# A change to a kernel

A Trainium2 kernel in raw Bass. Each change is traced through the code before it is run; then its result is given, and at the end why.

## The inputs

From the reference program:

~~~python
D_MODEL = 1024
BATCH = 1
SEQ = 512
DEPTH = 1
LRU_WIDTH = 512
LRU_BLOCKS = 8
LRU_BLOCK_DIM = LRU_WIDTH // LRU_BLOCKS
LRU_CONV = 4
LRU_C = 8.0
N_HEADS = 8
HEAD_DIM = 64
ATT_WIDTH = N_HEADS * HEAD_DIM
MIX_WIDTH = LRU_WIDTH + ATT_WIDTH
IN_WIDTH = 2 * LRU_WIDTH + 3 * ATT_WIDTH
MOBA_BLOCK = 256
MOBA_TOPK = 3
Q_CHUNK = 32
D_FF = 3072
FFN_CONV = 3
PLE_DIM = 256
EPS = 1e-6
NEG = -1e30
kernel_name = "hymba_rglru_moba_convffn_ple"
_drawn_inputs = setup_inputs
def setup_inputs(seed: int = 0) -> dict:
    key = jax.random.key(seed)
    ks = jax.random.split(key, 24)
    f32 = jnp.float32
    def nrm(k, shape, scale):
        return jax.random.normal(k, shape, f32) * scale
    def gain(k, shape):
        return 1.0 + 0.05 * jax.random.normal(k, shape, f32)
    u = jax.random.uniform(ks[9], (DEPTH, LRU_WIDTH), f32, 0.9, 0.999)
    a0 = u ** (1.0 / LRU_C)
    lru_lambda = jnp.log(a0) - jnp.log1p(-a0)
    return {
        "x": nrm(ks[0], (BATCH, SEQ, D_MODEL), 1.0),
        "p": nrm(ks[1], (DEPTH, BATCH, SEQ, PLE_DIM), 1.0),
        "ln_mix": gain(ks[2], (DEPTH, D_MODEL)),
        "w_in": nrm(ks[3], (DEPTH, D_MODEL, IN_WIDTH), D_MODEL ** -0.5),
        "conv_w": nrm(ks[4], (DEPTH, LRU_CONV, LRU_WIDTH), LRU_CONV ** -0.5),
        "conv_b": nrm(ks[5], (DEPTH, LRU_WIDTH), 0.01),
        "gate_a_w": nrm(ks[6], (DEPTH, LRU_BLOCKS, LRU_BLOCK_DIM, LRU_BLOCK_DIM), LRU_BLOCK_DIM ** -0.5),
        "gate_a_b": nrm(ks[7], (DEPTH, LRU_WIDTH), 0.01),
        "gate_x_w": nrm(ks[8], (DEPTH, LRU_BLOCKS, LRU_BLOCK_DIM, LRU_BLOCK_DIM), LRU_BLOCK_DIM ** -0.5),
        "gate_x_b": nrm(ks[10], (DEPTH, LRU_WIDTH), 0.01),
        "lru_lambda": lru_lambda,
        "q_gain": gain(ks[11], (DEPTH, HEAD_DIM)),
        "k_gain": gain(ks[12], (DEPTH, HEAD_DIM)),
        "w_out": nrm(ks[13], (DEPTH, MIX_WIDTH, D_MODEL), MIX_WIDTH ** -0.5),
        "ln_ffn": gain(ks[14], (DEPTH, D_MODEL)),
        "w_up": nrm(ks[15], (DEPTH, D_MODEL, 2 * D_FF), D_MODEL ** -0.5),
        "ffn_conv_w": nrm(ks[16], (DEPTH, FFN_CONV, D_FF), FFN_CONV ** -0.5),
        "ffn_conv_b": nrm(ks[17], (DEPTH, D_FF), 0.01),
        "w_down": nrm(ks[18], (DEPTH, D_FF, D_MODEL), D_FF ** -0.5),
        "ln_ple": gain(ks[19], (DEPTH, D_MODEL)),
        "w_ple_gate": nrm(ks[20], (DEPTH, D_MODEL, D_MODEL), D_MODEL ** -0.5),
        "w_ple_proj": nrm(ks[21], (DEPTH, PLE_DIM, D_MODEL), PLE_DIM ** -0.5),
    }
def setup_inputs(seed=0):
    import zlib
    import numpy as np
    out = dict(_drawn_inputs(seed))
    spreads = {}
    factors = {'gate_a_b': 64.0,
     'gate_x_b': 60.922,
     'q_gain': 6.474,
     'k_gain': 7.162,
     'ffn_conv_b': 8.0,
     'ln_ple': 7.356,
     'conv_b': 2.798}
    for name, (base, spread) in spreads.items():
        noise = np.random.default_rng([zlib.crc32(name.encode()), seed]).standard_normal(out[name].shape)
        drawn = base * np.exp(spread * noise) if base else spread * noise
        out[name] = __import__('jax').numpy.asarray(drawn.astype(out[name].dtype))
    for name, factor in factors.items():
        out[name] = (out[name] * factor).astype(out[name].dtype)
    return out
~~~

## The kernel

This version passes the check below. Parts that the changes do not touch are left out, as marked.

~~~python
from contextlib import ExitStack
import concourse.bass as bass
from concourse import mybir
F32 = mybir.dt.float32
F32R = mybir.dt.float32r
I32 = mybir.dt.int32
ALU = mybir.AluOpType
ACT = mybir.ActivationFunctionType
AX = mybir.AxisListType
P = 128
T = 512
TT = T // P
D = 1024
KD = D // P
LRU = 512
LT = LRU // P
HEADS = 8
DH = 64
PAIRS = HEADS // 2
FF = 3072
FT = FF // P
PLE = 256
EPS = 1e-6
NEG = -1e30
RING = 4
CW = 1024
KB = 1024
C_XL = 0
C_GL = C_XL + LT
C_Q = C_GL + LT
C_K = C_Q + 4
C_V = C_K + 4
C_OL = C_V + 4
C_OA = C_OL + 4
C_UP = C_OA + 4
C_DN = C_UP + 2 * FT
C_PP = C_DN + 3 * KD
C_PG = C_PP + 2
N_CHUNKS = C_PG + 8
V_LN_MIX, V_CONV_W, V_CONV_B, V_BA, V_BX, V_LAM = 0, 8, 24, 28, 32, 36
V_LN_FFN, V_LN_PLE, V_QG, V_KG, NA = 40, 48, 56, 57, 58
V_FCW, V_FCB, NB = 58, 58 + 3 * FT, 4 * FT
NV = NA + NB
SCORES = ([((0, 3, 4, 0), (1, 3, 5, 0)), ((0, 1, 6, 0),)],
          [((0, 2, 4, 0), (1, 2, 5, 0)), ((0, 0, 4, 384), (1, 0, 5, 384)), ((1, 1, 6, 0),)])
STEPS = 2 * PAIRS
V_ORDER = (3, 0, 1, 2)
TURNED = [(0, 0, 512, (0,)), (512, 1, 512, (1, 3)), (1024, 2, 256, (2,))]
PV_BANK = 7
TEND = 0
FILL_BANK = [3, 7, 3, 3, 3, 3, 3, 3]
OA_BANK = [3, 4, 5, 6, 0, 1, 2, 7]
S_OFF = {3: 0, 2: 512, 0: 896, 1: 1024}
PT_OFF = {0: 0, 1: 512, 3: 896, 2: 1024}
S_COLS = 1280
def slope(h):
    return 2.0 ** (-8.0 * (h + 1) / HEADS)
def build(nc, x, x_t, p_t, lead_in, weights, vectors, gates, out):
    with ExitStack() as ctx:
        arena = 203 * KB
        base = [nc.sbuf_base + 31 & ~31]
        def at(name, shape, offset, dt=F32):
            return nc.alloc_sbuf_tensor_at(name, shape, dt, offset=base[0] + offset)
        def sem(name):
            return ctx.enter_context(nc.semaphore(name))
# ... lines 66 to 69 left out
        uhi = at("uhi", [P, KD, T], 64 * KB, F32R)
        ulo = at("ulo", [P, KD, T], 80 * KB, F32R)
        BIG = 96 * KB
# ... lines 73 to 85 left out
        qkThi = [at("qThi", [P, PAIRS, T], BIG + 76 * KB, F32R), at("kThi", [P, PAIRS, T], BIG + 84 * KB, F32R)]
        qkTlo = [at("qTlo", [P, PAIRS, T], 207 * KB, F32R), at("kTlo", [P, PAIRS, T], BIG, F32R)]
# ... lines 88 to 97 left out
        TMP = 192 * KB
# ... lines 99 to 115 left out
        pThi = at("pThi", [P, 2, T], 211 * KB, F32R)
        pTlo = at("pTlo", [P, 2, T], 215 * KB, F32R)
        ss1, rstd1 = (small[:, 4 * i:4 * i + 4] for i in range(2))
        z4, az4, e4, w4, s4, q4, h4 = (small[:, 16 + 4 * i:20 + 4 * i] for i in range(7))
        lam4 = vec[:, V_LAM:V_LAM + LT]
        spe4 = at("spe4", [P, LT], C0 + 2304)
        hb8 = at("hb8", [P, 2 * LT], C0 + 2336)
        assert C0 + 2400 + 160 <= 207 * KB and base[0] + 219 * KB <= nc.sbuf_usable_end
        def parts(st):
            return [part for group in SCORES[st % 2] for part in group]
        def parts_upto(st):
            return sum(len(parts(i)) for i in range(st))
        bank = [ctx.enter_context(nc.psum_tensor(f"bank{i}", [P, 512], F32)) for i in range(8)]
        mbank = [bank[i] for i in (3, 4, 0, 1, 2, 5, 6, 7)]
        slab_in = [sem(f"slab_in{k}") for k in range(KD)]
        raw_in = [sem(f"raw_in{s}") for s in range(RING)]
        w_hi, w_lo = sem("w_hi"), sem("w_lo")
        chunk_done = sem("chunk_done")
        x_in = [sem(f"x_in{j}") for j in range(TT)]
# ... lines 135 to 138 left out
        sp_step, sp_ok = sem("sp_step"), sem("sp_ok")
# ... lines 140 to 142 left out
        diag_ok, bc_done, rbc_ok = sem("diag_ok"), sem("bc_done"), sem("rbc_ok")
        lx_ok = sem("lx_ok")
        xs_ok, tap_ok, conv_step, gs_ok, gelu_ok = (sem(n) for n in ("xs_ok", "tap_ok", "conv_step", "gs_ok", "gelu_ok"))
        gw_hi, gw_lo, xc_hi, xc_lo = sem("gw_hi"), sem("gw_lo"), sem("xc_hi"), sem("xc_lo")
        gates_done, r_ok, i_ok, tanh_ok, sqrt_ok = (sem(n) for n in ("gates_done", "r_ok", "i_ok", "tanh_ok", "sqrt_ok"))
        den_ok, lru_step, y_ok, y_hi, y_lo = (sem(n) for n in ("den_ok", "lru_step", "y_ok", "y_hi", "y_lo"))
        sq_ok, red_ok, qk_step, qk_ms, qk_std, qk_norm_ok = (
            sem(n) for n in ("sq_ok", "red_ok", "qk_step", "qk_ms", "qk_std", "qk_norm_ok"))
        qk_t, qkT_hi, qkT_lo = sem("qk_t"), sem("qkT_hi"), sem("qkT_lo")
        v_hi, v_lo, qg_ok = sem("v_hi"), sem("v_lo"), sem("qg_ok")
        s_done, logit_ok, exp_ok, rinv_ok, prob_ok, top_ok = (
            sem(n) for n in ("s_done", "logit_ok", "exp_ok", "rinv_ok", "prob_ok", "top_ok"))
        pt_done, prT_hi, prT_lo, pv_done = (sem(n) for n in ("pt_done", "prT_hi", "prT_lo", "pv_done"))
        pv_moved, att_ok, att_hi, att_lo = (sem(n) for n in ("pv_moved", "att_ok", "att_hi", "att_lo"))
        half_done = sem("half_done")
        part_ok = sem("part_ok")
        res_add = sem("res_add")
        sqr, acc_ok, sos_done = sem("sqr"), sem("acc_ok"), sem("sos_done")
        g_out, f_tap, f_conv, f_gelu, v_out, f_prod, act_hi, act_lo = (
# ... lines 162 to 168 left out
            def load(c, s):
                if isinstance(c, int) and c < 2 * RING:
                    sp.wait_ge(half_lo, 2 * (c - RING) + 3)
                else:
                    sp.wait_ge(w_lo, c - (2 * RING - 1))
                sp.dma_start(raw[s][:, :], weights[bass.ds(c * P, P), :]).then_inc(raw_in[s], 16)
            def load_slab(k):
                sp.dma_start(res[:, k, :], x_t[:, k, :]).then_inc(slab_in[k], 16)
            def load_x(j):
                sp.dma_start(xtok[:, j, :], x[j * P:(j + 1) * P, :]).then_inc(x_in[j], 16)
            def load_half(k):
                half_cols = slice((k % 2) * LRU, (k % 2 + 1) * LRU)
                sp.dma_start(raw[k // 2][:, half_cols], weights[(k // 2) * P:(k // 2 + 1) * P, half_cols]).then_inc(half_in[k], 16)
# ... lines 182 to 225 left out
        def _(pool):
            nc.gpsimd.memset(ident[:, :], 0.0).then_inc(pool_step, 1)
            pool.wait_ge(pool_step, 1)
            nc.gpsimd.affine_select(out=ident[:, :], in_=ident[:, :], compare_op=ALU.not_equal, fill=1.0, base=0,
                                    pattern=[[-1, P]], channel_multiplier=1).then_inc(ident_ok, 1)
            nc.gpsimd.memset(ones[:, :], 1.0).then_inc(ident_ok, 1)
            nc.gpsimd.iota(iota[:, :], pattern=[[1, T]], base=-(T - P), channel_multiplier=-1).then_inc(pool_step, 1)
            pool.wait_ge(pool_step, 2)
            nc.gpsimd.tensor_copy(dist[:, :], iota[:, :]).then_inc(pool_step, 1)
            pool.wait_ge(pool_step, 3)
            nc.gpsimd.affine_select(out=dist[:, :], in_=dist[:, :], compare_op=ALU.is_ge, fill=NEG, base=T - P,
                                    pattern=[[-1, T]], channel_multiplier=1).then_inc(dist_ok, 1)
            def lo_part(c, s):
                pool.wait_ge(w_hi, c - (RING - 1))
                nc.gpsimd.tensor_tensor(wlo[s][:, 0:CW // 2], raw[s][:, 0:CW // 2], whi[s][:, 0:CW // 2].bitcast(F32), ALU.subtract)
                nc.gpsimd.tensor_tensor(wlo[s][:, CW // 2:CW], raw[s][:, CW // 2:CW], whi[s][:, CW // 2:CW].bitcast(F32),
                                        ALU.subtract).then_inc(w_lo, 1)
            for n in range(KD + 1):
                k = max(n - 1, 0)
                w = slice(n * 2 * P, (n + 1) * 2 * P) if n < 2 else slice((k % 2) * LRU, (k % 2 + 1) * LRU)
                pool.wait_ge(half_hi, n + 1)
                nc.gpsimd.tensor_tensor(wlo[k // 2][:, w], raw[k // 2][:, w] if n else lead[:, KD:KD + 2 * P],
                                        whi[k // 2][:, w].bitcast(F32), ALU.subtract).then_inc(half_lo, 1)
            for c in range(RING, 2 * RING):
                lo_part(c, c % RING)
            pool.wait_ge(gw_hi, 1)
            nc.gpsimd.tensor_tensor(gwlo[:, :, :, :], gw[:, :, :, :], gwhi[:, :, :, :].bitcast(F32), ALU.subtract).then_inc(gw_lo, 1)
            with pool.Fori(2, C_OA // RING) as i:
                for s in range(RING):
                    lo_part(s + i * RING, s)
            def att_split(pair):
                pool.wait_ge(att_ok, 2 * pair + 2)
                pool.wait_ge(att_hi, pair + 1)
                nc.gpsimd.tensor_tensor(mixlo[:, LT + pair, :], tmp[:, 3, :], mixhi[:, LT + pair, :].bitcast(F32),
                                        ALU.subtract).then_inc(att_lo, 1)
            def both_parts(c, s):
                pool.wait_ge(raw_in[s], 16 * (c // RING))
                pool.wait_ge(chunk_done, c - (RING - 1))
                nc.gpsimd.tensor_copy(whi[s][:, :], raw[s][:, :]).then_inc(w_hi, 1)
                lo_part(c, s)
            both_parts(C_OA, 0)
            both_parts(C_OA + 1, 1)
            att_split(0)
            both_parts(C_OA + 2, 2)
            att_split(1)
            both_parts(C_OA + 3, 3)
            att_split(2)
            with pool.Fori(C_UP // RING, N_CHUNKS // RING) as i:
                for s in range(RING):
                    lo_part(s + i * RING, s)
            for c in range(N_CHUNKS // RING * RING, N_CHUNKS):
                lo_part(c, c % RING)
        @block.scalar
        def _(act):
            act.dma_start(lead[:, :], lead_in[:, :]).then_inc(half_in[0], 16)
            def hi_part(c, s, use_done=True):
                act.wait_ge(raw_in[s], (c - s) * (16 // RING) if not isinstance(c, int) else 16 * (c // RING))
                if use_done:
                    act.wait_ge(chunk_done, c - (RING - 1))
                nc.scalar.activation(whi[s][:, :], raw[s][:, :], ACT.Copy).then_inc(w_hi, 1)
            def square_x(j):
                act.wait_ge(x_in[j], 16)
                if j:
                    act.wait_ge(row_sq, j - 1)
                nc.scalar.activation(junk[0][:, :], xtok[:, j, :], ACT.Square, accum_out=ss1[:, j:j + 1]).then_inc(row_sq, 1)
            def norm_x(c):
                act.wait_ge(slab_in[c], 16)
                nc.scalar.activation(uhi[:, c, :], res[:, c, :], ACT.Copy,
                                     scale=lead[:, c:c + 1]).then_inc(u_hi, 1)
            def hi_half(k):
                h = slice((k % 2) * LRU, (k % 2 + 1) * LRU)
                act.wait_ge(half_in[k], 16)
                nc.scalar.activation(whi[k // 2][:, h], raw[k // 2][:, h], ACT.Copy).then_inc(half_hi, 1)
# ... lines 299 to 303 left out
            for k in range(1, KD):
                norm_x(k)
                hi_half(k)
                if k == 4:
                    act.wait_ge(sp_step, 1)
                    nc.scalar.activation(e4, az4, ACT.Exp, scale=-1.0).then_inc(exp_lam, 1)
                    square_x(0)
            square_x(2)
# ... lines 312 to 320 left out
            def tap(m):
                act.wait_ge(xs_ok, m + 1)
                nc.scalar.activation(bank[m][:, :], lq[:, m, :], ACT.Identity,
                                     bias=vec[:, V_CONV_B + m:V_CONV_B + m + 1],
                                     scale=vec[:, V_CONV_W + 3 * LT + m:V_CONV_W + 3 * LT + m + 1]).then_inc(tap_ok, 1)
            def keep_conv(m):
                act.wait_ge(conv_step, 3 * (m + 1))
                if m < 2:
                    nc.scalar.activation(xchi[:, m, :], bank[m][:, :], ACT.Copy).then_inc(xc_hi, 1)
                nc.scalar.activation(lx[:, m, :], bank[m][:, :], ACT.Copy).then_inc(lx_ok, 1)
            def hi_conv(m):
                act.wait_ge(lx_ok, m + 1)
                act.wait_ge(gates_done, m - 1)
                nc.scalar.activation(xchi[:, m % 2, :], lx[:, m, :], ACT.Copy).then_inc(xc_hi, 1)
# ... lines 335 to 353 left out
            for m in range(LT):
# ... lines 355 to 363 left out
                act.wait_ge(exp_ok_lru, m + 1)
                nc.scalar.activation(lt[:, m, :], lt[:, m, :], ACT.Tanh, bias=sp4[:, m:m + 1], scale=sp4[:, m:m + 1]).then_inc(tanh_ok, 1)
                hi_part(12 + m, m)
            def qk_squares(w):
                act.wait_ge(rstd_ok, 1)
                act.wait_ge(chunk_done, C_Q + 4 * (w + 1))
                for j in range(TT):
                    if w:
                        act.wait_ge(red_ok, j + 1)
                    nc.scalar.activation(tmp[:, j, :], bank[4 * w + j][:, :], ACT.Square, scale=rstd1[:, j:j + 1]).then_inc(sq_ok, 1)
            def qk_sqrt(w):
                act.wait_ge(qk_ms, w + 1)
                nc.scalar.activation(ssq[:, w, :], ssq[:, w, :], ACT.Sqrt).then_inc(qk_std, 1)
            def qk_turned(w):
                if w == 0:
                    act.wait_ge(qg_ok, HEADS)
                for r in range(PAIRS):
                    act.wait_ge(qk_t, PAIRS * w + r + 1)
                    gain = qg4[:, r:r + 1] if w == 0 else vec[:, V_KG:V_KG + 1]
                    nc.scalar.activation(qkThi[w][:, r, :], bank[4 * w + r][:, :], ACT.Copy, scale=gain).then_inc(qkT_hi, 1)
            qk_squares(0)
            for m in range(LT):
                act.wait_ge(den_ok, m + 1)
                nc.scalar.activation(lt[:, m, :], lt[:, m, :], ACT.Sqrt, scale=0.25).then_inc(sqrt_ok, 1)
            qk_sqrt(0)
            hi_part(16, 0)
# ... lines 390 to 393 left out
            qk_squares(1)
            qk_sqrt(1)
            for m in range(LT):
                act.wait_ge(y_ok, m + 1)
                nc.scalar.activation(mixhi[:, m, :], lq[:, m, :], ACT.Copy).then_inc(y_hi, 1)
            hi_part(20, 0)
            hi_part(21, 1)
            qk_turned(1)
            hi_part(22, 2)
            hi_part(23, 3)
            def exps(st):
                for n, (e, i, _, _) in enumerate(parts(st)):
                    v = prob[(2 * (st // 2) + e) % 4][:, S_OFF[i]:S_OFF[i] + (i + 1) * P]
                    act.wait_ge(logit_ok, parts_upto(st) + n + 1)
                    nc.scalar.activation(v, v, ACT.Exp, bias=sm[:, st % 2, n:n + 1], scale=-1.0,
                                         accum_out=sm[:, st % 2, 10 + n:11 + n]).then_inc(exp_ok, 1)
            def top_scale(st):
                act.wait_ge(rinv_ok, st + 1)
                for n, (e, i, _, _) in enumerate(parts(st)):
                    if i >= TT - 2:
                        v = prob[(2 * (st // 2) + e) % 4][:, S_OFF[i]:S_OFF[i] + (i + 1) * P]
                        nc.scalar.activation(v, v, ACT.Copy, scale=sm[:, st % 2, 15 + n:16 + n]).then_inc(top_ok, 1)
            act.wait_ge(chunk_done, C_V + 4)
            for j in V_ORDER:
                nc.scalar.activation(vs[:, j, :, 0:DH], bank[j][:, :].rearrange("p (h d) -> p h d", d=DH), ACT.Copy,
                                     scale=rstd1[:, j:j + 1]).then_inc(v_hi, 1)
            def move_values(h):
                act.wait_ge(pv_done, h + 1)
                if h:
                    act.wait_ge(att_ok, h)
                to, of = DH * (h % 2), DH * (1 - h % 2)
                nc.scalar.activation(tmp[to:to + DH, 2, :], bank[PV_BANK][of:of + DH, :], ACT.Copy).then_inc(pv_moved, 1)
            def hi_att(pair):
                act.wait_ge(att_ok, 2 * pair + 2)
                nc.scalar.activation(mixhi[:, LT + pair, :], tmp[:, 3, :], ACT.Copy).then_inc(att_hi, 1)
            exps(0)
# ... lines 430 to 432 left out
            for h in range(HEADS):
                for part, (c0, b, w, _) in enumerate(TURNED):
                    act.wait_ge(pt_done, 3 * h + part + 1)
                    if h >= 2 and part == 0:
                        act.wait_ge(pv_done, h - 1)
                    nc.scalar.activation(prThi[h % 2][:, c0:c0 + w], bank[b][:, 0:w], ACT.Copy).then_inc(prT_hi, 1)
                if h:
                    move_values(h - 1)
# ... lines 441 to 448 left out
            def norm_hi(m):
                act.wait_ge(res_add, m + 1)
                nc.scalar.activation(uhi[:, m, :], res[:, m, :], ACT.Copy,
                                     scale=vec[:, m + V_LN_FFN:m + V_LN_FFN + 1]).then_inc(u_hi, 1)
            def square(m):
                if m >= 4:
                    act.wait_ge(acc_ok, m - 3)
                nc.scalar.activation(tmp[:, m % 4, :], res[:, m, :], ACT.Square).then_inc(sqr, 1)
# ... lines 457 to 501 left out
            def keep_pp(n):
                for t in range(TT):
                    if t < TT - 1:
                        act.wait_ge(pp_done, 3 * n + t + 1)
                    else:
                        act.wait_ge(chunk_done, C_PP + n + 1)
                    nc.scalar.activation(pp[:, 4 * n + t, :], mbank[4 * n + t][:, :], ACT.Copy).then_inc(pp_ok, 1)
            def sigmoid(n, m, c):
                act.wait_ge(gate_ok, n + 1)
                nc.scalar.activation(sg[:, m, c], sg[:, m, c], ACT.Sigmoid).then_inc(sig_ok, 1)
# ... lines 512 to 524 left out
        def _(dve):
            V = nc.vector
            def split_u(m, n, gain):
                dve.wait_ge(u_hi, n + 1)
                V.scalar_tensor_tensor(ulo[:, m, :], res[:, m, :],
                                       lead[:, m:m + 1] if gain == V_LN_MIX else vec[:, m + gain:m + gain + 1], uhi[:, m, :].bitcast(F32),
                                       ALU.mult, ALU.subtract).then_inc(u_lo, 1)
# ... lines 532 to 542 left out
            def step(ins):
                ins.then_inc(sp_step, 1)
                steps[0] += 1
                dve.wait_ge(sp_step, steps[0])
# ... lines 547 to 572 left out
            def conv(m):
                dve.wait_ge(tap_ok, m + 1)
                for k in range(1, 4):
                    w = V_CONV_W + (3 - k) * LT + m
                    V.scalar_tensor_tensor(bank[m][:, k:T], lq[:, m, 0:T - k], vec[:, w:w + 1], bank[m][:, k:T],
                                           ALU.mult, ALU.add).then_inc(conv_step, 1)
                    dve.wait_ge(conv_step, 3 * m + k)
            def scale_x(m):
                if m < LT - 1:
                    dve.wait_ge(xl_done, m + 1)
                else:
                    dve.wait_ge(chunk_done, LT)
                V.tensor_tensor(lq[:, m, :], bank[m][:, :], rbc[:, :], ALU.mult).then_inc(xs_ok, 1)
            def lo_conv(m):
                dve.wait_ge(xc_hi, m + 1)
                if m < 2:
                    dve.wait_ge(lx_ok, m + 1)
                V.tensor_tensor(xclo[:, m % 2, :], bank[m][:, :] if m < 2 else lx[:, m, :], xchi[:, m % 2, :].bitcast(F32),
                                ALU.subtract).then_inc(xc_lo, 1)
            def scale_g(m):
                dve.wait_ge(chunk_done, C_GL + m + 1)
                V.tensor_tensor(lg[:, m, :], bank[4 + m][:, :], rbc[:, :], ALU.mult).then_inc(gs_ok, 1)
# ... lines 595 to 610 left out
            def lru_next(ins):
                ins.then_inc(lru_step, 1)
                n_step[0] += 1
                dve.wait_ge(lru_step, n_step[0])
            def den(m):
                dve.wait_ge(i_ok, m + 1)
                dve.wait_ge(lx_ok, m + 1)
                lru_next(V.scalar_tensor_tensor(li[:, m, :], li[:, m, :], 1.0, lx[:, m, :], ALU.add, ALU.mult))
                dve.wait_ge(tanh_ok, m + 1)
                V.scalar_tensor_tensor(lx[:, m, :], lq[:, m, :], 1.0, lt[:, m, :], ALU.add, ALU.mult).then_inc(den_ok, 1)
                dve.wait_ge(den_ok, m + 1)
                lru_next(V.tensor_scalar(lx[:, m, :], lx[:, m, :], -1.0, 1.0, ALU.mult, ALU.add))
            def scan(m):
                dve.wait_ge(sqrt_ok, m + 1)
                lru_next(V.scalar_tensor_tensor(lt[:, m, :], lq[:, m, :], 1.0, lt[:, m, :], ALU.add, ALU.mult))
                lru_next(V.memset(lt[:, m, 0:1], 0.5))
                lru_next(V.tensor_tensor(li[:, m, :], li[:, m, :], lt[:, m, :], ALU.mult))
                lru_next(V.tensor_tensor_scan(lt[:, m, :], lx[:, m, :], li[:, m, :], 0.0, ALU.mult, ALU.add))
                dve.wait_ge(gelu_ok, m + 1)
                V.tensor_tensor(lq[:, m, :], lt[:, m, :], lg[:, m, :], ALU.mult).then_inc(y_ok, 1)
            def y_split(m):
                dve.wait_ge(y_hi, m + 1)
                V.tensor_tensor(mixlo[:, m, :], lq[:, m, :], mixhi[:, m, :].bitcast(F32), ALU.subtract).then_inc(y_lo, 1)
            def qk_sums(w):
                for j in range(TT):
                    dve.wait_ge(sq_ok, TT * w + j + 1)
                    V.tensor_reduce(ssq[:, w, j * HEADS:(j + 1) * HEADS], tmp[:, j, :].rearrange("p (h d) -> p h d", d=DH),
                                    AX.X, ALU.add).then_inc(red_ok, 1)
                dve.wait_ge(red_ok, TT * (w + 1))
                V.tensor_scalar(ssq[:, w, :], ssq[:, w, :], 1.0 / DH, EPS, ALU.mult, ALU.add).then_inc(qk_ms, 1)
            def qk_scale(w):
                dve.wait_ge(qk_std, w + 1)
                V.reciprocal(ssq[:, w, :], ssq[:, w, :]).then_inc(qk_step, 1)
                dve.wait_ge(qk_step, 2 * w + 1)
                v = ssq[:, w, :].rearrange("p (j h) -> p j h", h=HEADS)
                V.tensor_tensor(v, v, rstd1.unsqueeze(2).to_broadcast([P, TT, HEADS]), ALU.mult).then_inc(qk_step, 1)
                dve.wait_ge(qk_step, 2 * w + 2)
                for j in range(TT):
                    r = ssq[:, w, j * HEADS:(j + 1) * HEADS].unsqueeze(2).to_broadcast([P, HEADS, DH])
                    V.tensor_tensor(qk_tok[w][:, j, :].rearrange("p (h d) -> p h d", d=DH),
                                    bank[4 * w + j][:, :].rearrange("p (h d) -> p h d", d=DH), r, ALU.mult).then_inc(qk_norm_ok, 1)
            def qk_split(w):
                for r in range(PAIRS):
                    dve.wait_ge(qkT_hi, PAIRS * w + r + 1)
                    gain = qg4[:, r:r + 1] if w == 0 else vec[:, V_KG:V_KG + 1]
                    V.scalar_tensor_tensor(qkTlo[w][:, r, :], bank[4 * w + r][:, :], gain,
                                           qkThi[w][:, r, :].bitcast(F32), ALU.mult, ALU.subtract).then_inc(qkT_lo, 1)
# ... lines 658 to 678 left out
            def logits(st):
                if st == 0:
                    dve.wait_ge(dist_ok, 1)
                    dve.wait_ge(qk_norm_ok, 2 * TT)
                    dve.wait_ge(qk_t, 2 * PAIRS)
                p = st // 2
                dve.wait_ge(s_done, st + 1)
                if p >= 2:
                    dve.wait_ge(pt_done, 3 * (2 * p - 2))
                for n, (e, i, b, c0) in enumerate(parts(st)):
                    w = (i + 1) * P
                    V.tensor_tensor_reduce(prob[(2 * p + e) % 4][:, S_OFF[i]:S_OFF[i] + w], bank[b][:, c0:c0 + w],
                                           dist[:, (TT - 1 - i) * P:T], -slope(2 * p + e), -3.0 * NEG, ALU.add, ALU.min,
                                           sm[:, st % 2, n:n + 1]).then_inc(logit_ok, 1)
            def normalise(st):
                dve.wait_ge(exp_ok, parts_upto(st + 1))
                k = len(parts(st))
                V.reciprocal(sm[:, st % 2, 15:15 + k], sm[:, st % 2, 10:10 + k]).then_inc(rinv_ok, 1)
                dve.wait_ge(rinv_ok, st + 1)
                for n, (e, i, _, _) in enumerate(parts(st)):
                    if i >= TT - 2:
                        continue
                    v = prob[(2 * (st // 2) + e) % 4][:, S_OFF[i]:S_OFF[i] + (i + 1) * P]
                    V.tensor_scalar(v, v, sm[:, st % 2, 15 + n:16 + n], None, ALU.mult).then_inc(prob_ok, 1)
            def add_lru(m):
                if m % 2:
                    dve.wait_ge(chunk_done, C_OL + m // 2 + 1)
                else:
                    dve.wait_ge(half_done, m // 2 + 1)
                V.tensor_tensor(res[:, m, :], res[:, m, :], bank[FILL_BANK[m]][:, :], ALU.add).then_inc(part_ok, 1)
            def v_split(n):
                j = V_ORDER[n]
                dve.wait_ge(v_hi, n + 1)
                V.scalar_tensor_tensor(vs[:, j, :, DH:2 * DH], bank[j][:, :].rearrange("p (h d) -> p h d", d=DH), rstd1[:, j:j + 1],
                                       vs[:, j, :, 0:DH].bitcast(F32), ALU.mult, ALU.subtract).then_inc(v_lo, 1)
            v_split(0)
            logits(0)
            for n in range(1, TT):
                v_split(n)
            add_lru(0)
            normalise(0)
            logits(1)
            add_lru(1)
            normalise(1)
            def att_split(pair):
                dve.wait_ge(att_ok, 2 * pair + 2)
                dve.wait_ge(att_hi, pair + 1)
                V.tensor_tensor(mixlo[:, LT + pair, :], tmp[:, 3, :], mixhi[:, LT + pair, :].bitcast(F32),
                                ALU.subtract).then_inc(att_lo, 1)
            def add_values(h):
                dve.wait_ge(pv_moved, h + 1)
                if h % 2 == 0 and h:
                    dve.wait_ge(att_lo, h // 2)
                r = slice(DH * (h % 2), DH * (h % 2 + 1))
                V.tensor_tensor(tmp[r, 3, :], bank[PV_BANK][r, :], tmp[r, 2, :], ALU.add).then_inc(att_ok, 1)
            for h in range(HEADS):
# ... lines 735 to 738 left out
                for part, (c0, b, w, _) in enumerate(TURNED):
                    dve.wait_ge(prT_hi, 3 * h + part + 1)
                    V.tensor_tensor(prTlo[h % 2][:, c0:c0 + w], bank[b][:, 0:w], prThi[h % 2][:, c0:c0 + w].bitcast(F32),
                                    ALU.subtract).then_inc(prT_lo, 1)
# ... lines 743 to 748 left out
            def add_square(m):
                dve.wait_ge(sqr, m + 1)
                if m == 0:
                    V.tensor_copy(acc[:, :], tmp[:, 0, :]).then_inc(acc_ok, 1)
                else:
                    dve.wait_ge(acc_ok, m)
                    V.tensor_tensor(acc[:, :], acc[:, :], tmp[:, m % 4, :], ALU.add).then_inc(acc_ok, 1)
# ... lines 756 to 795 left out
            def down(i, m):
                dve.wait_ge(chunk_done, i * 12 + (C_DN + 3 * m + 3))
                V.tensor_tensor(res[:, i * 4 + m, :], res[:, i * 4 + m, :], mbank[4 + m][:, :], ALU.add).then_inc(res_add, 1)
                dve.wait_ge(u_hi, i * 4 + (2 * KD + m + 1))
                V.scalar_tensor_tensor(ulo[:, i * 4 + m, :], res[:, i * 4 + m, :], vec[:, bass.ds(i * 4 + (V_LN_PLE + m), 1)],
                                       uhi[:, i * 4 + m, :].bitcast(F32), ALU.mult, ALU.subtract).then_inc(u_lo, 1)
                dve.wait_ge(sqr, i * 4 + (KD + m + 1))
                dve.wait_ge(acc_ok, i * 4 + (KD + m))
                V.tensor_tensor(acc[:, :], acc[:, :], tmp[:, 2 + m % 2, :], ALU.add).then_inc(acc_ok, 1)
# ... lines 805 to 818 left out
            def finish(n, m, c, source):
                V.tensor_tensor(sg[:, m, c], source, rbc[:, c], ALU.mult).then_inc(gate_ok, 1)
                dve.wait_ge(pp_ok, m + 1)
                dve.wait_ge(sig_ok, n + 1)
                V.tensor_tensor(sg[:, m, c], sg[:, m, c], pp[:, m, c], ALU.mult).then_inc(mul_ok, 1)
                dve.wait_ge(mul_ok, n + 1)
                V.tensor_tensor(fin[:, m, c], sg[:, m, c], res[:, m, c], ALU.add).then_inc(fin_ok, 1)
            for m in range(KD - 1):
                dve.wait_ge(chunk_done, C_PG + m + 1)
                finish(m, m, slice(0, T), mbank[m][:, :])
            for half in range(2):
                dve.wait_ge(last_done, half + 1)
                finish(KD - 1 + half, KD - 1, slice(half * (T // 2), (half + 1) * (T // 2)), mbank[7 * (1 - half)][:, 0:T // 2])
        @block.tensor
        def _(pe):
            mm = nc.tensor.matmul
            def three(o, ahi, alo, bhi, blo, start, stop):
                mm(o, ahi, bhi, start=start, stop=False)
                mm(o, ahi, blo, start=False, stop=False)
                return mm(o, alo, bhi, start=False, stop=stop)
            def channels(c, s, o, vhi, vlo, k0, n_k, start, stop, w0=0, done=True, before=None):
                pe.wait_ge(w_lo, c - (RING - 1))
                for k in range(n_k):
                    if before:
                        before(k)
                    w = slice((w0 + k) * P, (w0 + k + 1) * P)
                    last = three(o, whi[s][:, w], wlo[s][:, w], vhi[:, k0 + k, :], vlo[:, k0 + k, :],
                                 start and k == 0, stop and k == n_k - 1)
                if done:
                    last.then_inc(chunk_done, 1)
            def tokens(c, s, o, vhi, vlo, k0, start, stop, rows=None):
                pe.wait_ge(w_lo, c - (RING - 1))
                for j in range(TT):
                    for k in range(2):
                        t, w = slice(j * P, (j + 1) * P), slice(k * T, (k + 1) * T)
                        last = three(o[j][:, :], vhi[:, k0 + k, t], vlo[:, k0 + k, t], whi[s][:, w], wlo[s][:, w],
                                     start and k == 0, stop and k == 1)
                    if j == TT - 1:
                        last.then_inc(chunk_done, 1)
                    elif rows:
                        last.then_inc(rows, 1)
            def x_lru(k):
                s = k // 2
                w = [slice((k % 2) * LRU + m * P, (k % 2) * LRU + (m + 1) * P) for m in range(LT)]
                pe.wait_ge(u_hi, k + 1)
                pe.wait_ge(half_hi, k + 2 if k else 1)
                for m in range(LT):
                    if k == 0 and m == 2:
# ... lines 867 to 869 left out
                for m in range(LT):
                    mm(bank[m][:, :], whi[s][:, w[m]], ulo[:, k, :], start=False, stop=False)
                pe.wait_ge(half_lo, k + 2 if k else 1)
                for m in range(LT):
                    if k == 0 and m == 2:
                        pe.wait_ge(half_lo, 2)
                    last = mm(bank[m][:, :], wlo[s][:, w[m]], uhi[:, k, :], start=False, stop=False)
                if k % 2:
                    last.then_inc(chunk_done, 1)
            def x_lru_last(m):
                for k in (KD - 2, KD - 1):
                    if m == 0:
                        pe.wait_ge(u_lo, k + 1)
                        pe.wait_ge(half_lo, k + 2)
                    w = slice((k % 2) * LRU + m * P, (k % 2) * LRU + (m + 1) * P)
                    last = three(bank[m][:, :], whi[3][:, w], wlo[3][:, w], uhi[:, k, :], ulo[:, k, :], False, k == KD - 1)
                last.then_inc(xl_done if m < LT - 1 else chunk_done, 1)
            def row_scale():
                pe.wait_ge(ident_ok, 2)
                pe.wait_ge(diag_ok, TT)
                mm(bank[7][:, :], ones[:, :], tmp[:, 3, :], start=True, stop=True).then_inc(bc_done, 1)
            pe.wait_ge(ident_ok, 1)
            for n in range(14):
# ... lines 893 to 895 left out
            for m in range(LT):
                x_lru_last(m)
            before = {0: lambda k: row_scale() if k == 4 else None, 3: lambda k: pe.wait_ge(rbc_ok, 1) if k == 0 else None}
            for m in range(LT):
                channels(C_GL + m, m, bank[4 + m][:, :], uhi, ulo, 0, KD, True, True, before=before.get(m))
            pe.wait_ge(gw_lo, 1)
            for s in range(4):
# ... lines 903 to 906 left out
                for g in range(2):
                    last = three(bank[4 + 2 * (s % 2) + g][:, :], gwhi[:, g, s, :], gwlo[:, g, s, :],
                                 xchi[:, s % 2, :], xclo[:, s % 2, :], True, True)
                last.then_inc(gates_done, 1)
                if s == 0:
                    pe.wait_ge(lx_ok, LT)
                    pe.wait_ge(xc_lo, 2)
                tokens(C_Q + s, s, bank[0:4], uhi, ulo, 2 * s, s == 0, s == 3)
            def turn(w):
                pe.wait_ge(qk_norm_ok, TT * (w + 1))
                for r in range(PAIRS):
                    for j in range(TT):
                        last = nc.tensor.transpose(bank[4 * w + r][:, j * P:(j + 1) * P],
                                                   qk_tok[w][:, j, r * P:(r + 1) * P], ident[:, :])
                    last.then_inc(qk_t, 1)
            pe.wait_ge(i_ok, LT)
            for s in range(4):
                tokens(C_K + s, s, bank[4:8], uhi, ulo, 2 * s, s == 0, s == 3)
                if s == 2:
                    turn(0)
            pe.wait_ge(qkT_lo, PAIRS)
            for s in range(4):
                tokens(C_V + s, s, bank[0:4], uhi, ulo, 2 * s, s == 0, s == 3)
                if s == 2:
                    turn(1)
            def scores(st):
                p = st // 2
                if st:
                    pe.wait_ge(logit_ok, parts_upto(st))
                    pe.wait_ge(qkT_lo, PAIRS + p + 1)
                for group in SCORES[st % 2]:
                    for term in range(3):
                        for e, i, b, c0 in group:
                            if st == 0 and term == 0:
                                pe.wait_ge(qkT_lo, PAIRS + b - 3)
                            r, w = slice(DH * e, DH * (e + 1)), (i + 1) * P
                            q = (qkThi, qkTlo, qkThi)[term][0][r, p, i * P:w]
                            k = (qkThi, qkThi, qkTlo)[term][1][r, p, 0:w]
                            last = mm(bank[b][:, c0:c0 + w], q, k, start=term == 0, stop=term == 2)
                last.then_inc(s_done, 1)
            def turn_probs(h):
                pe.wait_ge(prob_ok, 4 * (h // 2 + 1))
                pe.wait_ge(top_ok, 4 * (h // 2 + 1))
                if h:
                    pe.wait_ge(prT_lo, 3 * h)
                for c0, b, _, key_tiles in TURNED:
                    for kt in key_tiles:
                        for i in range(kt, TT):
                            src = prob[h % 4][:, S_OFF[i] + kt * P:S_OFF[i] + (kt + 1) * P]
                            at_ = PT_OFF[kt] - c0 + (i - kt) * P
                            last = nc.tensor.transpose(bank[b][:, at_:at_ + P], src, ident[:, :])
                    last.then_inc(pt_done, 1)
            def values(h):
                pe.wait_ge(prT_lo, 3 * (h + 1))
                if h:
                    pe.wait_ge(att_ok, h)
                else:
                    pe.wait_ge(part_ok, 2)
                for kt in range(TT):
                    w = T - kt * P
                    v = vs[:, kt, h, :]
                    for n, src in enumerate((prThi[h % 2], prTlo[h % 2])):
                        last = mm(bank[PV_BANK][:, kt * P:T], v, src[:, PT_OFF[kt]:PT_OFF[kt] + w],
                                  start=kt == 0 and n == 0, stop=kt == TT - 1 and n == 1)
                last.then_inc(pv_done, 1)
            def out_lru(h):
                c, s = C_OL + h // 2, h // 2
                pe.wait_ge(w_lo, c - (RING - 1))
                pe.wait_ge(y_lo, LT)
                pe.wait_ge(v_lo, 1)
                if h == 1:
                    pe.wait_ge(qkT_lo, 2 * PAIRS)
                if h >= 2:
                    pe.wait_ge(part_ok, h if h > 2 else 1)
                for k in range(LT):
                    w = slice(k * 2 * P + (h % 2) * P, k * 2 * P + (h % 2 + 1) * P)
                    last = three(bank[FILL_BANK[h]][:, :], whi[s][:, w], wlo[s][:, w], mixhi[:, k, :], mixlo[:, k, :],
                                 k == 0, k == LT - 1)
                last.then_inc((half_done, chunk_done)[h % 2], 1)
            def out_att(s, tiles):
                pe.wait_ge(w_lo, C_OA + s - (RING - 1))
                for k, half in sorted(((k, half) for k in tiles for half in range(2)), key=lambda o: (o[0] // 2, o[1])):
                    if k == 0 and (s, half) in ((0, 0), (0, 1), (2, 0), (3, 0)):
                        pe.wait_ge(*{(0, 0): (part_ok, KD), (0, 1): (logit_ok, 4 * HEADS), (2, 0): (prT_lo, 3 * HEADS),
                                     (3, 0): (att_ok, HEADS)}[s, half])
                    pe.wait_ge(att_lo, k + 1)
                    w = slice(k * 2 * P + half * P, k * 2 * P + (half + 1) * P)
                    last = three(bank[OA_BANK[2 * s + half]][:, :], whi[s][:, w], wlo[s][:, w],
                                 mixhi[:, LT + k, :], mixlo[:, LT + k, :], k == 0, k == PAIRS - 1)
                if tiles[-1] == PAIRS - 1:
                    last.then_inc(chunk_done, 1)
            for st in range(3):
                scores(st)
                out_lru(st)
            pe.wait_ge(v_lo, TT)
            for h in range(HEADS):
                turn_probs(h)
# ... lines 1004 to 1031 left out
            def channel_sum(k):
                if k == 2:
                    pe.wait_ge(acc_ok, KD)
                    mm(mbank[7][:, :], ones[:, :], acc[:, :], start=True, stop=True).then_inc(sos_done, 1)
# ... lines 1036 to 1057 left out
            def project(n):
                s = (C_PP + n) % RING
                pe.wait_ge(w_lo, C_PP + n - (RING - 1))
                for t in range(TT):
                    if n:
                        pe.wait_ge(res_add, 2 * KD - 3 + t)
                    for k in range(2):
                        w = slice(k * T + t * P, k * T + (t + 1) * P)
                        last = three(mbank[4 * n + t][:, :], whi[s][:, w], wlo[s][:, w], pThi[:, k, :], pTlo[:, k, :],
                                     k == 0, k == 1)
                    last.then_inc(pp_done if t < TT - 1 else chunk_done, 1)
# ... lines 1069 to 1072 left out
            def gate_first(k):
                pe.wait_ge(u_lo, 2 * KD + k + 1)
            def channel_sum_3(k):
                if k == 0:
                    pe.wait_ge(acc_ok, 2 * KD)
                    pe.wait_ge(pp_ok, KD)
                    mm(mbank[7][:, :], ones[:, :], acc[:, :], start=True, stop=True).then_inc(sos_done, 1)
# ... lines 1080 to 1095 left out
def kernel(**inputs):
# ... lines 1097 to 1101 left out
    def chunk(w, r0, nk, c0, width):
        return w[r0:r0 + nk * P, c0:c0 + width].reshape(nk, P, width).transpose(1, 0, 2).reshape(P, nk * width)
    def columns(v):
        return v.reshape(-1, P).T
# ... lines 1106 to 1127 left out
    for name, v in packed.items():
        v = np.ascontiguousarray(v)
        arrays[f"in_{name}"] = v
        args.append(nc.dram_tensor(f"in_{name}", list(v.shape), mybir.dt.from_np(v.dtype), kind="ExternalInput").ap())
    out = nc.dram_tensor("out", [P, KD, T], F32, kind="ExternalOutput").ap()
# ... lines 1133 to 1136 left out
~~~

## The check

Each version is built for the chip and then run in the instruction-level simulator with its race detector on. The run must end, and the outputs must be finite and agree with the reference within bounds. A version can fail by a data race, a semaphore race, a deadlock, NaN or inf, wrong values, a read of memory that it has not written, or a refusal by the build. The simulator fills memory that was never written with NaN and refuses most reads of bytes that still belong to an earlier tile. The race detector takes semaphore waits and drains, with what follows from them, as order. Queue order serves between TensorE's matmuls and transposes, except in the row-tile case below; on another engine it does not order a compute instruction's write after an earlier compute instruction's read, whatever the distance. It also counts as data races, when nothing orders them, two engines on one PSUM bank and 32-partition quadrant, reads included; two matmuls from different row tiles of one tiling mode into one bank and quadrant; and two Pool instructions in which different Q7 cores both read or both write the same 16 partitions, the cores being counted from each operand's start partition. A wait on an engine's compute instruction covers its earlier compute instructions. Most reads of SBUF or PSUM bytes last written under another tensor's name are refused, padding included.

## Change 1, to the kernel above

~~~diff
--- before.py
+++ after.py
@@ -41,14 +41,14 @@
 V_LN_FFN, V_LN_PLE, V_QG, V_KG, NA = 40, 48, 56, 57, 58
 V_FCW, V_FCB, NB = 58, 58 + 3 * FT, 4 * FT
 NV = NA + NB
-SCORES = ([((0, 3, 4, 0), (1, 3, 5, 0)), ((0, 1, 6, 0),)],
-          [((0, 2, 4, 0), (1, 2, 5, 0)), ((0, 0, 4, 384), (1, 0, 5, 384)), ((1, 1, 6, 0),)])
+SCORES = ([((0, 3, 4, 0), (1, 3, 5, 0)), ((0, 1, 6, 0), (1, 1, 2, 256))],
+          [((0, 2, 4, 0), (1, 2, 5, 0)), ((0, 0, 4, 384), (1, 0, 5, 384))])
 STEPS = 2 * PAIRS
-V_ORDER = (3, 0, 1, 2)
+V_ORDER = (2, 0, 1, 3)
 TURNED = [(0, 0, 512, (0,)), (512, 1, 512, (1, 3)), (1024, 2, 256, (2,))]
 PV_BANK = 7
 TEND = 0
-FILL_BANK = [3, 7, 3, 3, 3, 3, 3, 3]
+FILL_BANK = [0, 7, 3, 3, 3, 3, 3, 3]
 OA_BANK = [3, 4, 5, 6, 0, 1, 2, 7]
 S_OFF = {3: 0, 2: 512, 0: 896, 1: 1024}
 PT_OFF = {0: 0, 1: 512, 3: 896, 2: 1024}
@@ -149,7 +149,7 @@
         sq_ok, red_ok, qk_step, qk_ms, qk_std, qk_norm_ok = (
             sem(n) for n in ("sq_ok", "red_ok", "qk_step", "qk_ms", "qk_std", "qk_norm_ok"))
         qk_t, qkT_hi, qkT_lo = sem("qk_t"), sem("qkT_hi"), sem("qkT_lo")
-        v_hi, v_lo, qg_ok = sem("v_hi"), sem("v_lo"), sem("qg_ok")
+        v_rows, v_hi, v_lo, qg_ok = sem("v_rows"), sem("v_hi"), sem("v_lo"), sem("qg_ok")
         s_done, logit_ok, exp_ok, rinv_ok, prob_ok, top_ok = (
             sem(n) for n in ("s_done", "logit_ok", "exp_ok", "rinv_ok", "prob_ok", "top_ok"))
         pt_done, prT_hi, prT_lo, pv_done = (sem(n) for n in ("pt_done", "prT_hi", "prT_lo", "pv_done"))
@@ -263,11 +263,15 @@
                 pool.wait_ge(chunk_done, c - (RING - 1))
                 nc.gpsimd.tensor_copy(whi[s][:, :], raw[s][:, :]).then_inc(w_hi, 1)
                 lo_part(c, s)
+            pool.wait_ge(prob_ok, 4)
             both_parts(C_OA, 0)
+            pool.wait_ge(prob_ok, 6)
             both_parts(C_OA + 1, 1)
             att_split(0)
+            pool.wait_ge(prob_ok, 10)
             both_parts(C_OA + 2, 2)
             att_split(1)
+            pool.wait_ge(prob_ok, 14)
             both_parts(C_OA + 3, 3)
             att_split(2)
             with pool.Fori(C_UP // RING, N_CHUNKS // RING) as i:
@@ -400,7 +404,8 @@
             hi_part(21, 1)
             qk_turned(1)
             hi_part(22, 2)
-            hi_part(23, 3)
+            act.wait_ge(sp_ok, 3)
+            nc.scalar.activation(e4, az4, ACT.Exp, scale=-1.0)
             def exps(st):
                 for n, (e, i, _, _) in enumerate(parts(st)):
                     v = prob[(2 * (st // 2) + e) % 4][:, S_OFF[i]:S_OFF[i] + (i + 1) * P]
@@ -413,10 +418,14 @@
                     if i >= TT - 2:
                         v = prob[(2 * (st // 2) + e) % 4][:, S_OFF[i]:S_OFF[i] + (i + 1) * P]
                         nc.scalar.activation(v, v, ACT.Copy, scale=sm[:, st % 2, 15 + n:16 + n]).then_inc(top_ok, 1)
-            act.wait_ge(chunk_done, C_V + 4)
-            for j in V_ORDER:
+            for n, j in enumerate(V_ORDER):
+                if n < TT - 1:
+                    act.wait_ge(v_rows, n + 1)
+                else:
+                    act.wait_ge(chunk_done, C_V + 4)
                 nc.scalar.activation(vs[:, j, :, 0:DH], bank[j][:, :].rearrange("p (h d) -> p h d", d=DH), ACT.Copy,
                                      scale=rstd1[:, j:j + 1]).then_inc(v_hi, 1)
+            hi_part(23, 3)
             def move_values(h):
                 act.wait_ge(pv_done, h + 1)
                 if h:
@@ -711,10 +720,10 @@
                 dve.wait_ge(v_hi, n + 1)
                 V.scalar_tensor_tensor(vs[:, j, :, DH:2 * DH], bank[j][:, :].rearrange("p (h d) -> p h d", d=DH), rstd1[:, j:j + 1],
                                        vs[:, j, :, 0:DH].bitcast(F32), ALU.mult, ALU.subtract).then_inc(v_lo, 1)
-            v_split(0)
+            for n in range(TT - 1):
+                v_split(n)
             logits(0)
-            for n in range(1, TT):
-                v_split(n)
+            v_split(TT - 1)
             add_lru(0)
             normalise(0)
             logits(1)
@@ -846,14 +855,14 @@
                                  start and k == 0, stop and k == n_k - 1)
                 if done:
                     last.then_inc(chunk_done, 1)
-            def tokens(c, s, o, vhi, vlo, k0, start, stop, rows=None):
+            def tokens(c, s, o, vhi, vlo, k0, start, stop, rows=None, order=range(TT)):
                 pe.wait_ge(w_lo, c - (RING - 1))
-                for j in range(TT):
+                for j in order:
                     for k in range(2):
                         t, w = slice(j * P, (j + 1) * P), slice(k * T, (k + 1) * T)
                         last = three(o[j][:, :], vhi[:, k0 + k, t], vlo[:, k0 + k, t], whi[s][:, w], wlo[s][:, w],
                                      start and k == 0, stop and k == 1)
-                    if j == TT - 1:
+                    if j == order[-1]:
                         last.then_inc(chunk_done, 1)
                     elif rows:
                         last.then_inc(rows, 1)
@@ -926,7 +935,7 @@
                     turn(0)
             pe.wait_ge(qkT_lo, PAIRS)
             for s in range(4):
-                tokens(C_V + s, s, bank[0:4], uhi, ulo, 2 * s, s == 0, s == 3)
+                tokens(C_V + s, s, bank[0:4], uhi, ulo, 2 * s, s == 0, s == 3, *((v_rows, V_ORDER) if s == 3 else ()))
                 if s == 2:
                     turn(1)
             def scores(st):
@@ -937,8 +946,10 @@
                 for group in SCORES[st % 2]:
                     for term in range(3):
                         for e, i, b, c0 in group:
-                            if st == 0 and term == 0:
+                            if st == 0 and term == 0 and b > 2:
                                 pe.wait_ge(qkT_lo, PAIRS + b - 3)
+                            elif st == 0 and term == 0:
+                                pe.wait_ge(v_lo, 1)
                             r, w = slice(DH * e, DH * (e + 1)), (i + 1) * P
                             q = (qkThi, qkTlo, qkThi)[term][0][r, p, i * P:w]
                             k = (qkThi, qkThi, qkTlo)[term][1][r, p, 0:w]
@@ -949,6 +960,8 @@
                 pe.wait_ge(top_ok, 4 * (h // 2 + 1))
                 if h:
                     pe.wait_ge(prT_lo, 3 * h)
+                else:
+                    pe.wait_ge(part_ok, 1)
                 for c0, b, _, key_tiles in TURNED:
                     for kt in key_tiles:
                         for i in range(kt, TT):
@@ -973,11 +986,14 @@
                 c, s = C_OL + h // 2, h // 2
                 pe.wait_ge(w_lo, c - (RING - 1))
                 pe.wait_ge(y_lo, LT)
-                pe.wait_ge(v_lo, 1)
-                if h == 1:
+                if h == 0:
+                    pe.wait_ge(v_lo, 2)
+                elif h == 1:
                     pe.wait_ge(qkT_lo, 2 * PAIRS)
-                if h >= 2:
-                    pe.wait_ge(part_ok, h if h > 2 else 1)
+                elif h == 2:
+                    pe.wait_ge(v_lo, TT)
+                else:
+                    pe.wait_ge(part_ok, h)
                 for k in range(LT):
                     w = slice(k * 2 * P + (h % 2) * P, k * 2 * P + (h % 2 + 1) * P)
                     last = three(bank[FILL_BANK[h]][:, :], whi[s][:, w], wlo[s][:, w], mixhi[:, k, :], mixlo[:, k, :],
~~~

### Trace

1. The diff in order.
   - `SCORES`: each step now has four parts. Even steps gain `(1, 1, 2, 256)`, which is bank 2, columns 256 to 511. Odd steps lose `(1, 1, 6, 0)`.
   - `V_ORDER` becomes (2, 0, 1, 3), and `FILL_BANK[0]` goes from 3 to 0.
   - New semaphore `v_rows`.
   - Pool: four added waits on `prob_ok` (4, 6, 10, 14) before the `both_parts` calls.
   - Scalar: an `Exp` from `az4` into `e4` after `sp_ok` 3, the V copies wait on `v_rows`, and `hi_part(23, 3)` moves behind them.
   - Vector: three `v_split` calls precede `logits(0)`.
   - Tensor: `tokens` takes `order`, `scores(0)` waits on `v_lo` for bank 2, `turn_probs(0)` waits on `part_ok` 1, and the `out_lru` waits change.

2. Do the part counts still agree? `parts_upto` gives 0, 4, 8, 12, 16, ..., 32, where the old split was 3 and 5. `out_att` waits for `(logit_ok, 4 * HEADS)`, which is 32, still the total. In `normalise`, parts with i below 2 number two on an even step and two on an odd step, so `prob_ok` is 2(st+1). `top_ok` gains two per step. `turn_probs(h)` asks for 4(h//2+1) of each, which is both steps of the pair. The columns of `sm` used are 0..3, 10..13 and 15..18, inside the old five-part ranges. Counts agree.

3. Does V arrive in the order its readers expect? With s == 3, `tokens` gets `v_rows, V_ORDER`. Banks 2, 0 and 1 raise `v_rows` to 1, 2, 3, and bank 3, as `order[-1]`, raises `chunk_done` to 20. Scalar waits 1, 2, 3, then `C_V + 4` = 20, in the same order. Each `v_split(n)` waits on `v_hi` n+1. The tensor engine is then writing another bank. Closed by `act.wait_ge(v_rows, n + 1)`.

4. Are banks 0, 3 and 7 free for the fills? `out_lru(0)` writes bank 0 after `v_lo` 2, which covers both readers of banks 2 and 0. `add_lru(0)` reads it and posts `part_ok` 1, and `turn_probs(0)` waits for that before transposing into bank 0. `out_lru(1)` still waits for `qkT_lo` 8 on bank 7. `out_lru(2)` writes bank 3 after `v_lo` 4, the last V bank. Later fills wait on `part_ok` h. Closed.

5. `scores(0)` in bank 2: the wait `pe.wait_ge(v_lo, 1)` follows the Vector read of bank 2, and that read followed the Scalar copy. The two matmuls of the second group come from different row tiles, rows 0..63 and 64..127, but go to banks 6 and 2. That meets the PSUM page's rule on row tiles. `start` in bank 2 clears bits over the whole bank, but no other accumulation group is open there then. Closed for step 0.

6. Can the moved chunk or the Pool waits lock up? `hi_part(23, 3)` needs `chunk_done` 20, already met by the last V copy. Pool `lo_part(23)` feeds `out_lru(6)` much later, and `both_parts` comes after it, so the `w_hi` increments stay ordered. `prob_ok` 4 needs `normalise(1)`, whose predecessors `add_lru(0)` and `add_lru(1)` use chunks 20 and 21 only. `prob_ok` 6, 10 and 14 mean `normalise` of steps 2, 4 and 6. `att_split(0)` stands after 6 and before 10, and `att_split(1)` before 14. `add_values(2)` and `add_values(4)` want `att_lo` 1 and 2. If step h+2 is handled in Vector trip h, those waits close no cycle. The exact placement lies in left-out lines.

7. The added `Exp` reads `az4` and rewrites `e4`, legal SBUF operands. Whether `sp_ok` reaches 3 is in left-out lines. The semaphore is an existing one and the old softplus readers lie far earlier. Nothing printed reads `e4` later.

8. Bank 2 after step 0: who else uses it? `TURNED` contains `(1024, 2, 256, (2,))`, so every `turn_probs(h)` transposes into columns 0..255 of bank 2. Scalar copies them to `prThi` and Vector subtracts into `prTlo`. The new score part sits in columns 256..511 of the same bank and all four quadrants. The PSUM page says that two engines on one bank and quadrant collide even on disjoint columns, reads included. Column separation therefore closes nothing.

9. Trip by trip. Before the head loop the tensor engine issues `scores(0)`, `scores(1)`, `scores(2)`. Step 2 is even, so `scores(2)` leaves head 3's i=1 scores in bank 2, to be read by `logits(2)`. `scores(2)` itself waits for `logit_ok` 8, so it does not collide with `logits(0)`. The next tensor work is `out_lru(2)`, `v_lo` 4 and `turn_probs(0)`. The last waits for `prob_ok` 4, `top_ok` 4 and `part_ok` 1.

10. Does one of those waits imply that `logits(2)` has read bank 2? `prob_ok` 4 is posted by `normalise(1)`. The printed Vector stream is `logits(1)`, `add_lru(1)`, `normalise(1)`, with `logits(2)` later, inside the head loop. `top_ok` 4 is step 1, and `part_ok` 1 is `add_lru(0)`. None covers `logits(2)`, whose count would be `logit_ok` 12. The transposes into bank 2 can run while Vector reads the scores.

11. Could Vector's own placement order it? If `logits(2)` stood after the `prT_hi` loop of head 0, `dve.wait_ge(prT_hi, 3)` would put it behind the transposes. `scores(4)`, waiting for `logit_ok` 16, would then also follow the reads of head 1. If it stands before that loop, only `s_done` 3 guards it, and transpose and read are unordered. The placement is in lines 735 to 738 or 743 to 748. Four lines precede the part loop, enough for a logits call and a residual add. The six behind it must hold at least `add_values` and the last `att_split`, plausibly a `normalise` too. Early logits fits best, but this is not shown.

12. Middle trip under that placement: `scores(4)` writes bank 2, and `logits(4)` reads it at the start of Vector trip 2. `turn_probs(2)` asks for `prT_lo` 6, `prob_ok` 8 and `top_ok` 8, all reached before `logits(4)`. The same overlap recurs, and again at step 6. At the end, `out_att` takes bank 2 behind `att_ok` 8, which is late enough.

13. Weighing. Counts, V order and fills close on printed lines, the Pool waits only if step h+2 is handled in Vector trip h. The riskiest new access is the score part in bank 2. No wait on the tensor side separates `turn_probs(0)` from `logits(2)`, and only an unseen placement on Vector could. The forecast is a PSUM bank conflict in bank 2 between a transpose (or the Scalar copy of it) and the Vector logits read, with a pass possible if logits follow the part loop.

Verdict before the run: it fails with a data race (chance of passing: 39 in 100).

### Result

The version failed with a data race.

~~~text
PsumBankConflict: PSUM bank conflict (core 0): DVE READ(bank2) and the earlier PE WRITE(bank2) both use PSUM bank 2, partitions 0-31, and nothing orders them: the earlier instruction is PE instruction #633 and engine DVE is only synchronized with PE instructions through #623.
Prior Instruction I-2851 :  PE Matmult out=[dt.float32@bank2_set+128:[[512, 128], [1, 128]]] in=[dt.float32@ident_102_set:[[128, 128], [1, 128]], dt.float32@prob0_73_set+256:[[1280, 128], [1, 128]]] start_tensor_calc=True stop_tensor_calc=True is_transpose=True tile_size=(128, 128) tile_position=(0, 0)  update:S[pt_done]++1
Current Instruction I-1549 : DVE TENSOR_TENSOR_REDUCE_ADD_MIN out=[dt.float32@prob3_76_set+1024:[[1280, 128], [1, 256]], dt.float32@sm_108_set+3:[[40, 128], [1, 1]]] in=[dt.float32@bank2_set+256:[[512, 128], [1, 256]], dt.float32@dist_100_set+256:[[512, 128], [1, 256]], 3000000000000000300000000000000, -0.0625] isa_opcode=174 verify=True op_name=TENSOR_TENSOR_REDUCE_ADD_MIN rd1_en=True subdim=0 shape=CustomDveShape.TTSS imm2=0.0 row=2 perf_max=0 stateful=False 
~~~

## Trying a fix

Steps 8 to 11 found it: PE #633 is `turn_probs(0)` transposing `prob0` into bank 2 at +128; the DVE read at +256 is `logits(2)` writing `prob3`, synchronized only through PE #623. Moving `(1, 1, 2, 256)` to bank 6, ordered between row tiles, separates both users.

~~~diff
--- before.py
+++ after.py
@@ -42,5 +42,5 @@
 V_FCW, V_FCB, NB = 58, 58 + 3 * FT, 4 * FT
 NV = NA + NB
-SCORES = ([((0, 3, 4, 0), (1, 3, 5, 0)), ((0, 1, 6, 0), (1, 1, 2, 256))],
+SCORES = ([((0, 3, 4, 0), (1, 3, 5, 0)), ((0, 1, 6, 0),), ((1, 1, 6, 256),)],
           [((0, 2, 4, 0), (1, 2, 5, 0)), ((0, 0, 4, 384), (1, 0, 5, 384))])
 STEPS = 2 * PAIRS
@@ -151,4 +151,5 @@
         qk_t, qkT_hi, qkT_lo = sem("qk_t"), sem("qkT_hi"), sem("qkT_lo")
         v_rows, v_hi, v_lo, qg_ok = sem("v_rows"), sem("v_hi"), sem("v_lo"), sem("qg_ok")
+        s_top = sem("s_top")
         s_done, logit_ok, exp_ok, rinv_ok, prob_ok, top_ok = (
             sem(n) for n in ("s_done", "logit_ok", "exp_ok", "rinv_ok", "prob_ok", "top_ok"))
@@ -947,12 +948,14 @@
                     for term in range(3):
                         for e, i, b, c0 in group:
-                            if st == 0 and term == 0 and b > 2:
+                            if st == 0 and term == 0:
                                 pe.wait_ge(qkT_lo, PAIRS + b - 3)
-                            elif st == 0 and term == 0:
-                                pe.wait_ge(v_lo, 1)
+                            if b == 6 and e and term == 0:
+                                pe.wait_ge(s_top, p + 1)
                             r, w = slice(DH * e, DH * (e + 1)), (i + 1) * P
                             q = (qkThi, qkTlo, qkThi)[term][0][r, p, i * P:w]
                             k = (qkThi, qkThi, qkTlo)[term][1][r, p, 0:w]
                             last = mm(bank[b][:, c0:c0 + w], q, k, start=term == 0, stop=term == 2)
+                            if b == 6 and not e and term == 2:
+                                last.then_inc(s_top, 1)
                 last.then_inc(s_done, 1)
             def turn_probs(h):
~~~

Bank 2 then holds no scores, so every head's transposes and copies are clear of them. In bank 6, `s_top` orders rows 64 to 127 after rows 0 to 63, and `logit_ok` orders the next step. Four parts per step and all totals stay. The self-wait cannot lock up, since its increment precedes it in the queue. The remaining risk is another fault in the left-out head loops, hidden by the first. Chance of passing: 80 in 100.

The patched version passed the check.

The pass confirms that no scores in bank 2 are left to meet the transposes, and that `s_top` orders the two row tiles of bank 6; no chip ran it. This is a cure. It gives up the overlap of the two i = 1 parts, which bank 2 allowed, and keeps four parts per step and the rest of the change. No run tested the dropped `v_lo` 1 wait alone, but it guarded only bank 2.

## Why change 1 failed

The deciding rule is on the Trainium skill's PSUM page: two engines on one bank and quadrant collide even on disjoint columns, so the order must come from a wait. Before the change all scores lay in banks 4, 5 and 6, which `TURNED` does not use. On a chip, by that page, an overlap would raise `PSUM_COLLISION` and the read would mostly return wrong data.

The trace in hindsight. The forecast was right, by the real cause. Steps 8 to 10 decided it.

Step 6 is false in "use chunks 20 and 21 only": c is `C_OL + h // 2`, so `out_lru(0)` and `out_lru(1)` both use chunk 20 alone. The no-deadlock conclusion there is untouched, and the patched version ran to its end with those Pool waits.

Step 11 rested on left-out lines. The result settles it: DVE had not passed the `prT_hi` wait of head 0, so `logits(2)` stands before that part loop. The failing run also answers step 7: `logits(2)` follows `v_split(0)`, which needs a `v_hi` that Scalar posts only behind `act.wait_ge(sp_ok, 3)`, so `sp_ok` reached 3.

The recurrences in step 12 are not in the printed report and rest on left-out lines; with no scores in bank 2 they cannot occur in the patched version.

To carry over. When a change moves a matmul output into spare columns of a PSUM bank, list every access to that bank in the same quadrants, and find a wait or a drain that orders each against the new writes and reads made by another engine, since disjoint columns give no protection.
